# A change to a kernel

A Trainium2 kernel in Tile. Each change is traced through the code before it is run; then its result is given, and at the end why.

## The inputs

From the reference program:

~~~python
D_MODEL = 1024
BATCH = 1
SEQ = 512
DEPTH = 1
CHUNK = 64
Q_BLOCK = 128
A_HEADS = 8
A_HEAD_DIM = D_MODEL // 16
A_WIDTH = A_HEADS * A_HEAD_DIM
POOL_WINDOWS = (2, 4, 8, 16)
POOL_GROUPS = len(POOL_WINDOWS)
POOL_WIDTH = D_MODEL // 4
POOL_GROUP_DIM = POOL_WIDTH // POOL_GROUPS
CONV_WIDTH = D_MODEL // 4
CONV_K = 3
N_BRANCH = 3
MIX_WIDTH = A_WIDTH + POOL_WIDTH + CONV_WIDTH
D_FF = 4 * D_MODEL
RMS_EPS = 1e-6
NEG_INF = -1e30
IN_COLS = 3 * A_WIDTH + A_HEADS + POOL_WIDTH + 3 * CONV_WIDTH + N_BRANCH * D_MODEL
DEPTH_2 = 2
QBLOCK = 128
MAX_STREAM_OFFSET = 4096
D_SSD = D_MODEL
SSD_HEADDIM = 64
SSD_HEADS = D_SSD // SSD_HEADDIM
SSD_GROUPS = 4
D_STATE = 128
SSD_CONV = 4
SSD_CHUNK = CHUNK
D_CONV = D_MODEL
CONF_KERNEL = 31
DIFF_HEADS = 8
DIFF_DK = 64
DIFF_DV = 2 * DIFF_DK
D_ATTN = DIFF_HEADS * DIFF_DV
ROT_DIM = DIFF_DK // 4
ROPE_THETA = 500000.0
EPS = 1e-6
LN_EPS = 1e-5
N_EVEN = (DEPTH_2 + 1) // 2
N_ODD = DEPTH_2 // 2
EVEN_IN = sum(EVEN_SPLITS)
def setup_inputs(seed=0):
    out = dict(first_inputs(seed))
    for name, value in second_inputs(seed + 1).items():
        if name != "x":
            out[name + "_2"] = value
    return out
def setup_inputs(seed=0):
    import zlib
    import numpy as np
    out = dict(_drawn_inputs(seed))
    spreads = {}
    factors = {'g_mix_post': 2.772,
     'g_ff_pre': 2.807,
     'g_ff_post': 2.988,
     'b_f': 64.0,
     'pool_scale': 2.783,
     'a_conv_b_2': 3.073,
     'a_d_skip_2': 3.163,
     'a_dw_b_2': 5.842,
     'a_ln_w_2': 4.495,
     'a_ln_b_2': 8.0,
     'c_q_norm_w_2': 5.778,
     'c_k_norm_w_2': 5.145,
     'c_lq1_2': 4.558,
     'c_lk1_2': 8.0,
     'c_lk2_2': 8.0,
     'c_subln_w_2': 4.233}
    for name, (base, spread) in spreads.items():
        noise = np.random.default_rng([zlib.crc32(name.encode()), seed]).standard_normal(out[name].shape)
        drawn = base * np.exp(spread * noise) if base else spread * noise
        out[name] = __import__('jax').numpy.asarray(drawn.astype(out[name].dtype))
    for name, factor in factors.items():
        out[name] = (out[name] * factor).astype(out[name].dtype)
    return out
~~~

## The kernel

This version passes the check below. Parts that the changes do not touch are left out, as marked.

~~~python
import math
from contextlib import ExitStack
from itertools import chain
import numpy as np
import concourse.bass as bass
import concourse.tile as tile
from concourse import mybir
F32 = mybir.dt.float32
F32R = mybir.dt.float32r
BF16 = mybir.dt.bfloat16
AF = mybir.ActivationFunctionType
ALU = mybir.AluOpType
AX = mybir.AxisListType
P = 128
S = 512
D = 1024
NT = S // P
KB = D // P
NEG = -1e30
RMS_EPS = 1e-6
_COLS = [
    ("c", 8), ("b_ada", 48), ("g_mix_pre", 8), ("g_mix_post", 8), ("g_ff_pre", 8), ("g_ff_post", 8),
    ("pool_scale", 2), ("conv_w", 6), ("a_norm_w", 8), ("a_conv_w", 64), ("a_conv_b", 16), ("a_ssd_norm_w", 8),
    ("a_dw_w", 248), ("a_dw_b", 8), ("a_ln_w", 8), ("a_ln_b", 8), ("c_norm_w", 8), ("c_qn", 1), ("c_kn", 1), ("c_subln_w", 1),
# ... lines 25 to 29 left out
C2 = float(np.float32(0.0019352436065673828))
C3 = 2 * math.pi - C1 - C2
_OFF = {}
_n = 0
for _name, _w in _COLS + _ROWS:
    _OFF[_name] = (_n, _w)
    _n += _w
NCOLS = _n
# ... lines 38 to 43 stand in the diff
SB_E = {"t4": 3, "tc": 7, "ta": 5, "tk": 4, "u": 3, "tl": 3}
SB_O = {"t4": 3, "t2": 6, "ta": 9, "qs": 3, "tk": 2}
NW = 3
LNAT = 5
POOLJ = ()
PX = (1, 2)
PT = ()
PZ = True
WANT = 5.4
TCKW = dict(schedule_with_timeline_sim=True)
class Background:
    def __init__(self):
        self.jobs, self.credit, self.rate = [], 0.0, 0.0
    def add(self, job):
        self.jobs.append(job)
    def keep(self, n):
        while len(self.jobs) > n:
            self.step()
    def step(self):
        if next(self.jobs[0], None) is None:
            self.jobs.pop(0)
    def pump(self, c):
        self.credit += c * self.rate
        while self.credit > 0 and self.jobs:
            self.step()
            self.credit -= 0.66
        self.credit = min(self.credit, 0.0) if not self.jobs else self.credit
BG = Background()
def run(gen):
    for c in gen:
        BG.pump(c)
def fill(gen, want):
    got = 0.0
    while got < want:
        c = next(gen, None)
        if c is None:
            return
        got += c
        BG.pump(c)
def weave(main, filler):
    for want in main:
        fill(filler, want)
class Net:
    def __init__(self, ctx, tc, a):
        self.tc, self.nc, self.a = tc, tc.nc, a
        nc = self.nc
        pool = lambda name, **kw: ctx.enter_context(tc.tile_pool(name=name, bufs=1, **kw))
        self.cp = pool("cp")
        self.wp = pool("wp")
        self.ap = pool("ap")
        self.sm = pool("sm")
        self.dp = pool("dp", space=bass.MemoryType.DRAM)
        self.ctx = ctx
        self.phase_ctx = None
        self.phase(PS_A, SB_A)
        self.setup()
    def mark(self, label):
        ins = self.nc.cur_bb.bb.instructions
        MARKS.append((int(ins[-1].name.split("-")[1]) + 1, label))
    def phase(self, psum, sbuf):
        if self.phase_ctx is not None:
            self.phase_ctx.close()
        self.phase_ctx = self.ctx.enter_context(ExitStack())
        en = self.phase_ctx.enter_context
        self.ps = en(self.tc.tile_pool(name="ps", bufs=1, space=bass.MemoryType.PSUM, reuse_waits="tile"))
        self.tp = en(self.tc.tile_pool(name="tp", bufs=1, reuse_waits="tile"))
        self.psn, self.sbn = psum, sbuf
    def low(self, n=4000):
        return self.tc.high_priority(offset=-n)
    def bank(self, tag="g"):
        return self.ps.tile([P, 512], F32, tag=tag, name=f"ps_{tag}", bufs=self.psn[tag])
    def a8(self, shape, dt=F32, name="a8"):
        return self.ap.tile(shape, dt, tag="a8", name=name, bufs=12)
    def t4(self, shape, dt=F32, name="t4"):
        return self.tp.tile(shape, dt, tag="t4", name=name, bufs=self.sbn["t4"])
    def t2(self, shape, dt=F32, name="t2", tag="t2"):
        return self.tp.tile(shape, dt, tag=tag, name=name, bufs=self.sbn[tag])
    def small(self, n, name, bufs=3):
        return self.sm.tile([P, n], F32, tag=name, name=name, bufs=bufs)
    def col(self, name, i=0, n=1):
        o, w = _OFF[name]
        assert i + n <= w
        return self.cols[:, o + i:o + i + n]
    def setup(self):
# ... lines 128 to 131 left out
        self.ident = kc[:, 0:P]
# ... lines 133 to 142 left out
    def setup2(self):
        nc = self.nc
        nc.gpsimd.tensor_copy(out=self.ident_bf, in_=self.ident)
# ... lines 146 to 148 left out
    def wtile(self, src, nk, ncol, extra=False, pool=False):
# ... lines 150 to 158 left out
        for k0 in range(0, nk, step):
# ... lines 160 to 166 left out
    def split_scaled(self, x, hi, lo, scale, bias=None):
        nc = self.nc
        if bias is None:
            nc.scalar.activation(out=hi, in_=x, func=AF.Copy, scale=scale)
            nc.vector.scalar_tensor_tensor(out=lo, in0=x, scalar=scale, in1=hi.bitcast(F32), op0=ALU.mult, op1=ALU.subtract)
            return
        nc.scalar.activation(out=hi, in_=x, func=AF.Identity, scale=scale, bias=bias)
        full = self.t2(list(x.shape), name="full")
        nc.vector.tensor_scalar(out=full, in0=x, scalar1=scale, scalar2=bias, op0=ALU.mult, op1=ALU.add)
        nc.vector.tensor_tensor(out=lo, in0=full, in1=hi.bitcast(F32), op=ALU.subtract)
    def stack_heads(self, q, k, hp):
        nc = self.nc
        op = slice(64 - hp.start, 128 - hp.start)
        qs = self.t2([P, S], F32R, name="qs", tag="qs")
        ks = self.t4([P, 2, S], F32R, name="ks")
        nc.scalar.activation(out=qs[hp], in_=q[hp], func=AF.Copy)
        nc.vector.tensor_tensor(out=qs[op], in0=q[hp], in1=qs[hp].bitcast(F32), op=ALU.subtract)
        nc.scalar.activation(out=ks[hp, 0], in_=k[hp], func=AF.Copy)
        nc.scalar.activation(out=ks[op, 0], in_=k[hp], func=AF.Copy)
        for half in (hp, op):
            nc.vector.tensor_tensor(out=ks[half, 1], in0=k[hp], in1=ks[hp, 0].bitcast(F32), op=ALU.subtract)
        return qs, ks
# ... lines 189 to 200 left out
    def gemm_t(self, out, ws, act, t, kbs, first=True, last=True):
        for n, kb in enumerate(kbs):
            hi, lo = act[0][kb // 4], act[1][kb // 4]
            wh, wl = ws[n // 4]
            self.mm3(out, hi[:, kb % 4, t * P:(t + 1) * P], lo[:, kb % 4, t * P:(t + 1) * P],
                     wh[:, n % 4], wl[:, n % 4], first and n == 0, last and n == len(kbs) - 1)
            yield 0.65
    def wt2(self, w, c0, base=0, extra=False, pool=False):
        return [self.wtile(w[base + i * 512:base + (i + 1) * 512, c0:c0 + 512], 4, 512, extra and i == 1, pool) for i in range(2)]
    def act_tiles(self, nk=8, name="h"):
        return ([self.a8([P, 4, S], F32R, name=f"{name}_hi") for _ in range(nk // 4)],
                [self.a8([P, 4, S], F32R, name=f"{name}_lo") for _ in range(nk // 4)])
    def rstd(self, ssq, n, eps=RMS_EPS, w=1):
        nc = self.nc
        ms = self.small(w, f"ms{w}")
        nc.vector.tensor_scalar(out=ms, in0=ssq, scalar1=1.0 / n, scalar2=eps, op0=ALU.mult, op1=ALU.add)
        r = self.small(w, f"rs{w}")
        nc.gpsimd.tensor_tensor(out=r, in0=ms, in1=self.neghalf.to_broadcast([P, w]), op=ALU.pow)
        return r
    def norm_pre(self, x):
        nc = self.nc
        ssq = self.small(1, "ssq")
        junk = self.t2([P, D], BF16, name="junk")
# ... lines 224 to 228 left out
    def norm_post(self, xr, t, scol, bcol, act):
        nc = self.nc
        for h in range(2):
            pt = self.bank("p")
# ... lines 233 to 240 left out
    def post_norm(self, ps2, G, xin, xout):
        nc = self.nc
        ssq = self.small(2, "ssq2")
        junk = self.t2([P, D], BF16, name="junk")
# ... lines 245 to 259 left out
    def ada_chunk(self, j, raws=None):
        nc = self.nc
        acc = self.t2([P, 512], name="ada", tag="aa")
        for half in range(2):
            raw = raws[half] if raws else self.ada_raw(j, half)
            for k in range(4):
                sc = self.csilu[:, half * 4 + k:half * 4 + k + 1]
# ... lines 267 to 308 left out
        nc.vector.reciprocal(out=d, in_=d)
# ... lines 310 to 317 left out
    def block1(self):
# ... lines 319 to 341 left out
        for t in range(NT):
            ssq = self.small(1, "ssq")
            junk = self.t2([P, D], BF16, name="junk")
# ... lines 345 to 348 left out
            for hh in range(2):
                pt = self.bank("p")
# ... lines 351 to 396 left out
        pt = self.bank("p")
# ... lines 398 to 433 left out
        outs, sg0 = [], []
        filler = chain(self.pool_mixer(h, br, outs), self.short_conv(h, br), self.pool_out(outs), self.gate_units(h, sg0))
# ... lines 436 to 491 left out
    def gate_units(self, h, sg, jp=0):
        nc, a = self.nc, self.a
        for b in range(3):
            base = 2568 + b * 1024 + jp * 256
            w = self.wtile(a["w_in"][:, base:base + 256], 8, 256)
            if jp == 0 and b == 0:
                st = self.a8([P, 4, S], name="gate_a")
# ... lines 499 to 504 left out
    def attention(self, q, k, v, cum, rows, sel, br):
        nc = self.nc
        its = [(j, e, i) for j in range(4) for e in range(2) for i in range(NT)]
        st = {}
        po, rinv, osb = {}, {}, {}
        heads = {}
        def prep(h):
            j, e = h // 2, h % 2
            heads[h] = self.stack_heads(q[:, j, :], k[:, j, :], slice(e * 64, e * 64 + 64))
        def scores(n):
            j, e, i = its[n]
            h, nk = 2 * j + e, (i + 1) * P
            if e == 0 and i == 0:
                rinv[j] = self.small(8, "rinv", 2)
            sc = self.bank("s")
            qs, ks = heads[h]
            nc.tensor.matmul(sc[:, :nk], sel[:, h:h + 1].to_broadcast([40, P]), rows[0:40, :nk], start=True, stop=False)
            for part in range(2):
                nc.tensor.matmul(sc[:, :nk], qs[:, i * P:nk], ks[:, part, :nk], start=False, stop=False)
            nc.tensor.matmul(sc[:, i * P:nk], self.ident_bf, self.trineg_bf, start=False, stop=True)
            lg = self.t2([P, S], name="lg", tag="ta")
            nm = self.small(1, "nm")
            nc.vector.tensor_reduce(out=nm, in_=sc[:, :nk], axis=AX.X, op=ALU.max, negate=True)
            sm = self.small(1, "sum")
            nc.scalar.activation(out=lg[:, :nk], in_=sc[:, :nk], func=AF.Exp, bias=nm, accum_out=sm)
            nc.vector.reciprocal(out=rinv[j][:, 2 * i + e:2 * i + e + 1], in_=sm)
            st[n] = lg
        def transp(n):
            j, e, i = its[n]
            nk = (i + 1) * P
            lg = st[n]
            pt = self.bank("p")
            for b in range(i + 1):
                nc.tensor.transpose(pt[:, b * P:(b + 1) * P], lg[:, b * P:(b + 1) * P], self.ident)
            pT = self.t2([P, S], name="pT", tag="ta")
            nc.scalar.activation(out=pT[:, :nk], in_=pt[:, :nk], func=AF.Copy)
            st[n] = pT
        def values(n):
            j, e, i = its[n]
            h, pT = 2 * j + e, st.pop(n)
            if e == 0 and i == 0:
                po[j] = self.bank("o")
            oc = (2 * i + e) * 64
            for b in range(i + 1):
                nc.tensor.matmul(po[j][:, oc:oc + 64], pT[:, b * P:(b + 1) * P], v[:, b, h * 64:(h + 1) * 64],
                                 start=(b == 0), stop=(b == i))
            if e == 1 and i == NT - 1:
                o = self.t2([P, 8, 64], name="o", tag="ta")
                nc.vector.tensor_tensor(out=o, in0=po.pop(j).rearrange("p (a d) -> p a d", a=8),
                                        in1=rinv.pop(j).unsqueeze(2).to_broadcast([P, 8, 64]), op=ALU.mult)
                osb[j] = o
        def finish(j):
            o = osb.pop(j)
            pt = self.bank("p")
            for i in range(NT):
                nc.tensor.transpose(pt[:, i * P:(i + 1) * P], o[:, 2 * i:2 * i + 2, :].rearrange("p a d -> p (a d)"), self.ident)
            self.split(pt, br[0][0][:, j, :], br[1][0][:, j, :])
# ... lines 562 to 612 left out
    def short_conv(self, h, br):
        nc, a = self.nc, self.a
        ws = [self.wtile(a["w_in"][:, c0:c0 + 256], 8, 256) for c0 in (1800, 2056, 2312)]
# ... lines 616 to 633 left out
    def feed_forward(self, x1, h2, post):
# ... lines 635 to 643 left out
        def ff1(g):
            ws = [self.wtile(a["w_ff1"][:, g * 512 + i * 256:g * 512 + (i + 1) * 256], 8, 256) for i in range(2)]
# ... lines 646 to 664 left out
        xd = self.dp.tile([S, D], F32, name="x2d")
# ... lines 666 to 669 left out
        def ff2(g):
            ws = [[self.wtile(a["w_ff2"][g * 512:(g + 1) * 512, n * 512:(n + 1) * 512], 4, 512)] for n in range(2)]
# ... lines 672 to 705 left out
    def even(self, xd, ha, anorm):
# ... lines 707 to 710 left out
        def z_chunk(zc, after=()):
# ... lines 712 to 728 left out
        sm = lambda n: ssd[:, ("dt", "da", "cs", "ncs", "ecs", "dte", "etot").index(n), :]
# ... lines 730 to 737 left out
        def glu(j):
# ... lines 739 to 753 left out
            else:
                BG.add(long_conv(j, u))
        done = []
        def conv_done(j):
            done.append(j)
            if len(done) > 1:
                nc.gpsimd.tensor_tensor(out=ssum, in0=cvb(done[0]) if len(done) == 2 else ssum, in1=cvb(j), op=ALU.add)
        def pool_conv(j, ux):
# ... lines 762 to 764 left out
            nc.scalar.activation(out=o, in_=u, func=AF.Identity, scale=tap(30), bias=self.col("a_dw_b", j))
            for k in range(29, -1, -1):
                sh = 30 - k
                v = ux[:, 1 + k % 3, :]
                nc.scalar.activation(out=v[:, :S - sh], in_=u[:, :S - sh], func=AF.Copy, scale=tap(k))
# ... lines 770 to 772 left out
        def long_conv(j, u):
            o = self.bank("c")
            tap = lambda k: hwd[:, k * 8 + j:k * 8 + j + 1]
            nc.scalar.activation(out=o, in_=u, func=AF.Identity, scale=tap(30), bias=self.col("a_dw_b", j))
# ... lines 777 to 780 left out
            nc.scalar.activation(out=cvb(j), in_=o, func=AF.Copy)
            conv_done(j)
        def conv_units(g, outs):
            wx = self.wtile(w[:, 1024 + g * 256:1024 + (g + 1) * 256], 8, 256, pool=g in PX)
            wbc = self.wtile2([w[:, 2048 + g * P:2048 + (g + 1) * P], w[:, 2560 + g * P:2560 + (g + 1) * P]])
            for wt, c, ci in ((wx, 0, 2 * g), (wx, 1, 2 * g + 1), (wbc, 0, 8 + g), (wbc, 1, 12 + g)):
                p = self.bank()
                yield from self.gemm_f(p, wt, c * P, ha, all8)
                src = self.t2([P, S], name="xbc_in", tag="tc")
                nc.scalar.activation(out=src, in_=p, func=AF.Copy)
                o = self.t2([P, S], name="xbc", tag="tc")
                tap = lambda k: self.col("a_conv_w", k * 16 + ci)
                nc.scalar.activation(out=o, in_=p, func=AF.Identity, scale=tap(3), bias=self.col("a_conv_b", ci))
                for k in (2, 1, 0):
                    sh = 3 - k
                    if k == 0 and g in PT:
                        nc.scalar.activation(out=src, in_=src, func=AF.Copy, scale=tap(k))
# ... lines 798 to 800 left out
                nc.scalar.activation(out=o, in_=o, func=AF.Silu)
                outs.append(o)
        def dt_chain():
            pt = self.bank("p")
            for t in range(NT):
                nc.tensor.transpose(pt[:, t * 16:(t + 1) * 16], dF[:, t * P:(t + 1) * P], self.ident[0:16, 0:16])
            dt = sm("dt")
            nc.vector.tensor_tensor(out=v3(dt), in0=v3(pt[:, 0:64]), in1=bc(self.col("a_dt_bias", 0, 16)), op=ALU.add)
            l1 = self.log1p_exp(dt, 64, "tc")
            nc.vector.scalar_tensor_tensor(out=dt, in0=dt, scalar=0.0, in1=l1, op0=ALU.max, op1=ALU.add)
            am = self.small(16, "am", 1)
            nc.scalar.activation(out=am, in_=self.col("a_a_log", 0, 16), func=AF.Exp)
            da = sm("da")
            nc.vector.scalar_tensor_tensor(out=v3(da), in0=v3(dt), scalar=-1.0, in1=bc(am), op0=ALU.mult, op1=ALU.mult)
            yield 15.0
            pc = self.bank("p")
            for t in range(NT):
                sl = slice(t * 16, (t + 1) * 16)
                nc.tensor.matmul(pc[:, sl], self.tri, da[:, sl], start=True, stop=True)
                nc.tensor.matmul(pc[:, 64 + t * 16:80 + t * 16], self.ones, da[:, sl], start=True, stop=True)
            cs, ncs, ecs, dte, etot = sm("cs"), sm("ncs"), sm("ecs"), sm("dte"), sm("etot")
            nc.vector.tensor_copy(out=cs, in_=pc[:, 0:64])
            nc.vector.tensor_scalar(out=ncs, in0=cs, scalar1=-1.0, scalar2=None, op0=ALU.mult)
            nc.vector.tensor_tensor(out=dte, in0=pc[:, 64:128], in1=cs, op=ALU.subtract)
            nc.scalar.activation(out=dte, in_=dte, func=AF.Exp)
            nc.vector.tensor_tensor(out=dte, in0=dte, in1=dt, op=ALU.mult)
            nc.scalar.activation(out=etot, in_=pc[:, 64:128], func=AF.Exp)
            nc.scalar.activation(out=ecs, in_=cs, func=AF.Exp)
            yield 5.0
            pr = self.bank("p")
            for t in range(NT):
                nc.tensor.transpose(pr[0:16, t * P:(t + 1) * P], cs[:, t * 16:(t + 1) * 16], self.ident)
            full = self.t2([16, S], name="csrow_f", tag="tc")
            nc.scalar.activation(out=full, in_=pr[0:16, :], func=AF.Copy)
            nc.gpsimd.memset(rows.bitcast(F32), 0.0)
            nc.scalar.activation(out=rows[0:16], in_=full, func=AF.Copy)
            lo16 = self.t2([16, S], name="csrow_l", tag="tc")
            nc.vector.tensor_tensor(out=lo16, in0=full, in1=rows[0:16].bitcast(F32), op=ALU.subtract)
            nc.scalar.activation(out=rows[32:48], in_=lo16, func=AF.Copy)
        rows = self.t2([48, S], F32R, name="csrow", tag="tl")
        sel = self.sm.tile([48, 16], F32R, name="sel16")
        s32 = self.sm.tile([48, 16], F32, name="s3216")
        nc.sync.dma_start(out=s32, in_=a["sel16"])
        nc.gpsimd.tensor_copy(out=sel, in_=s32)
        def ssd_steps(g, outs, want):
            dt, ncs, ecs, dte, etot = sm("dt"), sm("ncs"), sm("ecs"), sm("dte"), sm("etot")
            x0, x1, bF, cF = outs
            xT = self.t4([P, NT, 256], name="xT")
            for t2 in range(2):
                px = self.bank("p")
                for tt in range(2):
                    t = t2 * 2 + tt
                    for b, xx in enumerate((x0, x1)):
                        nc.tensor.transpose(px[:, tt * 256 + b * P:tt * 256 + (b + 1) * P], xx[:, t * P:(t + 1) * P], self.ident)
                nc.scalar.activation(out=xT[:, t2 * 2:t2 * 2 + 2, :].rearrange("p t n -> p (t n)"), in_=px, func=AF.Copy)
            hd = lambda tl: v3(tl)[:, :, g * 4:(g + 1) * 4].unsqueeze(3).to_broadcast([P, NT, 4, 64])
            h4 = lambda tl: tl.rearrange("p t (h d) -> p t h d", h=4)
            xd = self.t4([P, NT, 256], name="xd")
            nc.gpsimd.tensor_tensor(out=h4(xd), in0=h4(xT), in1=hd(dt), op=ALU.mult)
            xds = self.t4([P, NT, 256], name="xds")
            nc.gpsimd.tensor_tensor(out=h4(xds), in0=h4(xT), in1=hd(dte), op=ALU.mult)
            nc.gpsimd.tensor_tensor(out=h4(xT), in0=h4(xT), in1=self.col("a_d_skip", 4 * g, 4).unsqueeze(1).unsqueeze(3).to_broadcast([P, NT, 4, 64]), op=ALU.mult)
            yield want
            pb = self.bank("p")
            for t in range(NT):
                nc.tensor.transpose(pb[:, t * P:(t + 1) * P], bF[:, t * P:(t + 1) * P], self.ident)
            bT = self.t2([P, NT, P], name="bT", tag="ta")
            nc.scalar.activation(out=bT.rearrange("p t n -> p (t n)"), in_=pb, func=AF.Copy)
# ... lines 869 to 871 left out
            cb = self.t2([P, S], name="cb", tag="ta")
            nc.scalar.activation(out=cb, in_=pcb, func=AF.Copy)
            Es = {}
            def decay(e):
                h = 4 * g + e
                pe = self.bank("p")
                nc.tensor.matmul(pe, sel[:, h:h + 1].to_broadcast([48, P]), rows[0:48, :], start=True, stop=False)
                nc.tensor.matmul(pe, self.ident_bf, self.segneg_bf.unsqueeze(1).to_broadcast([P, NT, P]), start=False, stop=True)
                E = self.t2([P, S], name="E", tag="ta")
                for c in range(NT):
                    nc.scalar.activation(out=E[:, c * P:(c + 1) * P], in_=pe[:, c * P:(c + 1) * P], func=AF.Exp,
                                         bias=ncs[:, c * 16 + h:c * 16 + h + 1])
                nc.gpsimd.tensor_tensor(out=E, in0=E, in1=cb, op=ALU.mult)
                Es[e] = E
            def diag(e):
                E = Es.pop(e)
# ... lines 888 to 904 left out
            def off(c):
                po = self.bank("p")
# ... lines 907 to 937 left out
            ssq = self.small(4, "ssq4")
            junk = self.t2([P, NT, 256], BF16, name="junk", tag="ta")
# ... lines 940 to 944 left out
            def turn():
                for b in range(2):
                    pt = self.bank("p")
                    for c in range(NT):
                        nc.tensor.transpose(pt[:, c * P:(c + 1) * P], xT[:, c, b * P:(b + 1) * P], self.ident)
                    kb = 2 * g + b
                    self.split_scaled(pt, ya[0][kb // 4][:, kb % 4, :], ya[1][kb // 4][:, kb % 4, :], self.col("a_ssd_norm_w", kb))
# ... lines 952 to 959 left out
        def zb_units(jp):
            wz = self.wtile(w[:, 5136 + jp * 256:5136 + (jp + 1) * 256], 8, 256)
            for c in range(2):
# ... lines 963 to 966 left out
                nc.scalar.activation(out=zz, in_=p, func=AF.Silu)
                zbs[j] = zz
        def gated(j):
            zz = zbs.pop(j)
            nc.vector.tensor_tensor(out=zz, in0=zz, in1=cvb(j), op=ALU.mult)
            self.split(zz, yb[0][j // 4][:, j % 4, :], yb[1][j // 4][:, j % 4, :])
# ... lines 973 to 975 left out
        def out_pre():
            ws = self.wt2(wo, 0)
            for t in range(2):
                pre[t] = self.bank()
                yield from self.gemm_t(pre[t], ws, ya, t, range(6), last=False)
            pre["w"] = ws
        cmean = self.cp.tile([P, P], F32, name="cmean")
        nc.vector.memset(cmean, 1.0 / D)
        def ln_steps():
            pm = self.bank("c")
            nc.tensor.matmul(pm, cmean, ssum, start=True, stop=True)
            sqs = self.t2([P, S], name="lnsq", tag="ta")
            for j in range(8):
                nc.vector.tensor_tensor(out=cvb(j), in0=cvb(j), in1=pm, op=ALU.subtract)
                sq = sqs if j == 0 else self.t2([P, S], name="sq", tag="ta")
                nc.scalar.activation(out=sq, in_=cvb(j), func=AF.Square)
# ... lines 992 to 997 left out
            r = self.rstd(pv[:, 0:4], 1, eps=1e-5, w=4)
            dg = self.t2([P, NT, P], name="dgr", tag="ta")
            nc.vector.tensor_tensor(out=dg, in0=self.ident.unsqueeze(1).to_broadcast([P, NT, P]),
                                    in1=r.unsqueeze(2).to_broadcast([P, NT, P]), op=ALU.mult)
# ... lines 1002 to 1005 left out
            rb = self.t2([P, S], name="rb", tag="ta")
            nc.scalar.activation(out=rb, in_=pb, func=AF.Copy)
            yb.extend(self.act_tiles(name="yb"))
            for j in range(8):
                nc.vector.tensor_tensor(out=cvb(j), in0=cvb(j), in1=rb, op=ALU.mult)
                nc.scalar.activation(out=cvb(j), in_=cvb(j), func=AF.Silu, scale=self.col("a_ln_w", j), bias=self.col("a_ln_b", j))
                gated(j)
        self.mark("glu/ssd")
        outs = [[] for _ in range(4)]
        BG.rate = 0.75
        base = chain(glu(0), conv_units(0, outs[0]), glu(1))
        fill(base, 2.0)
        weave(dt_chain(), base)
        run(base)
        base = chain(glu(2), conv_units(1, outs[1]), glu(3))
        weave(ssd_steps(0, outs[0], WANT), base)
        run(base)
        base = chain(glu(4), conv_units(2, outs[2]), glu(5))
        weave(ssd_steps(1, outs[1], WANT), base)
        run(base)
        base = chain(glu(6), z_chunk(1), conv_units(3, outs[3]), glu(7))
        weave(ssd_steps(2, outs[2], WANT * 1.4), base)
        run(base)
        base = chain(*(zb_units(jp) for jp in range(4)), out_pre())
        ln = ln_steps()
        def last_steps():
            for n, want in enumerate(ssd_steps(3, outs[3], 5.2)):
                if n == LNAT:
                    BG.keep(0)
                    next(ln)
                yield want
            yield "end"
            yield from ln
        last = last_steps()
        weave(iter(last.__next__, "end"), base)
        self.mark("aout1")
        x2.extend(self.a8([P, 2, D], name="x2") for _ in range(2))
        for t in range(NT):
            nc.sync.dma_start(out=x2[t // 2][:, t % 2, :], in_=xd[t * P:(t + 1) * P, :])
        def first_half():
            for n in range(2):
                ws = pre["w"] if n == 0 else self.wt2(wo, 512)
                for t in range(NT):
                    if n == 0 and t < 2:
                        p = pre[t]
                        yield from self.gemm_t(p, [(ws[1][0][:, 2:4], ws[1][1][:, 2:4])], ya, t, (6, 7), first=False)
                    else:
                        p = self.bank()
                        yield from self.gemm_t(p, ws, ya, t, all8)
                    xx = x2[t // 2][:, t % 2, n * 512:(n + 1) * 512]
                    nc.vector.tensor_tensor(out=xx, in0=p, in1=xx, op=ALU.add)
        base = chain(base, first_half())
        weave(last, base)
        run(base)
        self.mark("aout2")
        xd3 = self.dp.tile([S, D], F32, name="x3d")
        hc = self.act_tiles(name="hc")
        xr = []
        cnorm = lambda t: self.norm_post(xr[t], t, self.col("c_norm_w", 0, 8), None, hc)
        ws = [self.wt2(wo, n * 512, base=1024, extra=n == 1) for n in range(2)]
        self.phase(PS_A, SB_FF)
        for t in range(NT):
            xx = x2[t // 2][:, t % 2, :]
            for n in range(2):
                p = self.bank("s" if t % 2 else "g")
                run(self.gemm_t(p, ws[n], yb, t, all8))
                nc.vector.tensor_tensor(out=xx[:, n * 512:(n + 1) * 512], in0=p, in1=xx[:, n * 512:(n + 1) * 512], op=ALU.add)
                if t and n == 0:
                    cnorm(t - 1)
            xr.append(self.norm_pre(xx))
            nc.sync.dma_start(out=xd3[t * P:(t + 1) * P, :], in_=xx)
        return xd3, hc, cnorm
    def wtile2(self, srcs):
# ... lines 1079 to 1084 left out
        for k0 in range(0, 8, 4):
            self.split(raw[:, k0:k0 + 4], hi[:, k0:k0 + 4], lo[:, k0:k0 + 4], pool=True)
        return hi, lo
    def odd_consts(self):
# ... lines 1089 to 1113 left out
        for nm in ("q", "k"):
# ... lines 1115 to 1118 left out
            for i, (base, ww) in enumerate(((co, w1), (sn, w2), (co, w2), (sn, w1))):
                nc.vector.tensor_tensor(out=v3(cf[:, i, :]), in0=v3(base), in1=ww, op=ALU.mult)
            self.rot[nm] = cf
        self.qcol = self.small(1, "qcol", 1)
        nc.vector.tensor_scalar(out=self.qcol, in0=self.col("c_qn"), scalar1=0.125, scalar2=None, op0=ALU.mult)
        self.subcol = self.small(1, "subcol", 1)
        nc.vector.tensor_scalar(out=self.subcol, in0=self.col("c_subln_w"), scalar1=1.0 - LAM_INIT, scalar2=None, op0=ALU.mult)
        e = []
        for i in ("1", "2"):
            pr = w12[:, 4 + int(i), :]
            nc.vector.tensor_tensor(out=pr, in0=self.col(f"c_lq{i}", 0, 64), in1=self.col(f"c_lk{i}", 0, 64), op=ALU.mult)
            t = self.small(1, f"lam{i}", 1)
            nc.vector.tensor_reduce(out=t, in_=pr, axis=AX.X, op=ALU.add)
            nc.scalar.activation(out=t, in_=t, func=AF.Exp)
            e.append(t)
        self.nlam = self.small(1, "nlam", 1)
        nc.vector.tensor_tensor(out=self.nlam, in0=e[1], in1=e[0], op=ALU.subtract)
        nc.vector.tensor_scalar(out=self.nlam, in0=self.nlam, scalar1=-LAM_INIT, scalar2=None, op0=ALU.add)
        self.qneg = cp.tile([1, P], BF16, name="qneg")
        nc.vector.memset(self.qneg, 0.0)
        nc.vector.memset(self.qneg[:, 0:64], NEG)
        self.one_bf = cp.tile([1, 64], BF16, name="one_bf")
        nc.vector.memset(self.one_bf, 1.0)
    def odd(self, xd, hc, cnorm):
# ... lines 1143 to 1146 left out
        QB, KB_, VB, GB = 0, 1024, 2048, 3072
        qkv = {}
        def qk_chunk(nm, base, hf, colscale):
            ws = self.wt2(w, base + hf * 512)
            dst = self.a8([P, 4, S], name=nm)
            qkv[nm, hf] = dst
            cf = self.rot[nm]
            def turn(n, t):
                pt = self.bank("p")
                nf = n.rearrange("p m d -> p (m d)")
                for h in range(4):
                    nc.tensor.transpose(pt[:, h * P:(h + 1) * P], nf[:, h * P:(h + 1) * P], self.ident)
                nc.scalar.activation(out=dst[:, :, t * P:(t + 1) * P], in_=pt.rearrange("p (h q) -> p h q", h=4),
                                     func=AF.Copy, scale=colscale)
            late = []
            for t in range(NT):
                p = self.bank()
                yield from self.gemm_t(p, ws, hc, t, all8)
                n = self.t2([P, 8, 64], name="qn")
                p3 = p.rearrange("p (m d) -> p m d", m=8)
                nc.scalar.activation(out=n, in_=p3, func=AF.Square)
                ssq = self.small(8, "ssq8")
                nc.vector.tensor_reduce(out=ssq, in_=n, axis=AX.X, op=ALU.add)
                r = self.rstd(ssq, 64, w=8)
                nc.vector.tensor_tensor(out=n, in0=p3, in1=r.unsqueeze(2).to_broadcast([P, 8, 64]), op=ALU.mult)
                tm = self.t2([P, 256], name="rt", tag="tk").rearrange("p (i m d) -> p i m d", i=4, m=8)
                for i, src in ((0, 0), (1, 1), (2, 1), (3, 0)):
                    nc.gpsimd.tensor_tensor(out=tm[:, i], in0=n[:, :, src * 8:src * 8 + 8],
                                            in1=cf[:, i, t * 8:(t + 1) * 8].unsqueeze(1).to_broadcast([P, 8, 8]), op=ALU.mult)
# ... lines 1176 to 1183 stand in the diff
            while self.late and k:
                f, x = self.late.pop(0)
                f(*x)
                k -= 1
        def plain_chunk(base, hf, func, name, after=None):
            ws = self.wt2(w, base + hf * 512)
            dst = self.a8([P, NT, 512], name=name)
            qkv[name, hf] = dst
            for t in range(NT):
                p = self.bank()
                yield from self.gemm_t(p, ws, hc, t, all8)
                nc.scalar.activation(out=dst[:, t, :], in_=p, func=func)
# ... lines 1196 to 1284 stand in the diff
                    values(m - 3)
                if m - 5 >= 0 and (m - 5) % 4 == 3:
# ... lines 1287 to 1328 stand in the diff
        ctx.enter_context(tc.manual_schedule(engines={mybir.EngineType.PE}))
        net = Net(ctx, tc, a)
        def dump(x):
            if not isinstance(x, list):
                return nc.sync.dma_start(out=a["out"], in_=x)
            for t in range(NT):
                nc.sync.dma_start(out=a["out"][t * P:(t + 1) * P, :], in_=x[t // 2][:, t % 2, :])
        x1, h, post = net.block1()
# ... lines 1337 to 1345 left out
def layout(i):
# ... lines 1347 to 1358 left out
    ident = np.eye(P, dtype=f)
    tri = (ar[:, None] <= ar[None, :]).astype(f)
    trineg = np.where(ar[None, :] > ar[:, None], f(NEG), f(0))
    kc = np.concatenate([ident, tri, trineg, trineg.T], axis=1).astype(f)
# ... lines 1363 to 1383 left out
    d = {"cols": cols, "sel16": sel16, "positions": np.ascontiguousarray(z["positions_2"].reshape(NT, P).T), "kc": kc, "sel": sel, "invc": invc,
         "x": z["x"].reshape(S, D), "w_pool": z["w_pool"].reshape(4, 64, 64)}
# ... lines 1386 to 1404 left out
~~~

## The check

Each version is built for the chip and then run in the instruction-level simulator with its race detector on. The run must end, and the outputs must be finite and agree with the reference within bounds. A version can fail by a data race, a semaphore race, a deadlock, NaN or inf, wrong values, a read of memory that it has not written, or a refusal by the build. The simulator fills memory that was never written with NaN and refuses most reads of bytes that still belong to an earlier tile. Tile gives a tile its slot at its first write; tiles of one tag take their slots in the order in which the code first writes them, while other ready work may be reordered; a deadlock over slots is found when the kernel is built.

## Change 1, to the kernel above

~~~diff
--- before.py
+++ after.py
@@ -38,6 +38,7 @@
 BACC = dict(dynamic_dma_scratch_size=1024)
 MARKS = []
 PS_A = {"g": 2, "s": 3, "p": 2, "o": 1}
+PS_O = {"g": 2, "s": 3, "p": 2, "o": 1}
 PS_E = {"g": 2, "p": 2, "o": 2, "c": 2}
 SB_A = {"t4": 3, "t2": 6, "ta": 9, "qs": 2, "aa": 2}
 SB_FF = {"t4": 4, "t2": 14, "aa": 1}
@@ -1176,8 +1177,10 @@
                 nc.gpsimd.tensor_tensor(out=n[:, :, 0:8], in0=tm[:, 0], in1=tm[:, 1], op=ALU.subtract)
                 nc.gpsimd.tensor_tensor(out=n[:, :, 8:16], in0=tm[:, 2], in1=tm[:, 3], op=ALU.add)
                 late.append((n, t))
-                if len(late) > 2:
-                    turn(*late.pop(0))
+                flush(1)
+                if t >= 2:
+                    self.late.append((turn, late.pop(0)))
+                    flush(1)
             self.late.extend((turn, x) for x in late)
         self.late = []
         def flush(k=99):
@@ -1196,89 +1199,88 @@
                 if after and t == 0:
                     after()
                 flush(1)
-        def attn(hf, oh, want):
-            q, k, v = (qkv[n, hf] for n in ("q", "k", "v"))
-            its = [(hl, i) for hl in range(4) for i in range(NT)]
-            st, po, r1s, osb, heads = {}, {}, {}, {}, {}
-            def prep(n):
-                hl, m = n // 2, n % 2
-                heads[hl, m] = self.stack_heads(q[:, hl, :], k[:, hl, :], slice(m * 64, m * 64 + 64))
-            def scores(n):
-                hl, i = its[n]
-                nk = (i + 1) * P
-                if i == 0:
-                    r1s[hl] = self.small(4, "r1", 2)
-                r1 = r1s[hl]
-                e, s = [], []
-                for m in range(2):
-                    sc = self.bank("s")
-                    qs, ks = heads[hl, m]
-                    for part in range(2):
-                        nc.tensor.matmul(sc[:, :nk], qs[:, i * P:nk], ks[:, part, :nk], start=part == 0, stop=False)
-                    nc.tensor.matmul(sc[:, i * P + 64:nk], self.qneg, self.one_bf, start=False, stop=True)
-                    nm = self.small(1, "nm")
-                    nc.vector.tensor_reduce(out=nm, in_=sc[:, :nk], axis=AX.X, op=ALU.max, negate=True)
-                    et = self.t2([P, S], name="e", tag="ta")
-                    sm = self.small(1, f"sum{m}")
-                    nc.scalar.activation(out=et[:, :nk], in_=sc[:, :nk], func=AF.Exp, bias=nm, accum_out=sm)
-                    e.append(et)
-                    s.append(sm)
-                nc.vector.reciprocal(out=r1[:, i:i + 1], in_=s[0])
-                c = self.small(1, "cmix")
-                nc.vector.reciprocal(out=c, in_=s[1])
-                nc.vector.scalar_tensor_tensor(out=c, in0=c, scalar=s[0], in1=self.nlam, op0=ALU.mult, op1=ALU.mult)
-                nc.vector.scalar_tensor_tensor(out=e[0][:, :nk], in0=e[1][:, :nk], scalar=c, in1=e[0][:, :nk], op0=ALU.mult, op1=ALU.add)
-                st[n] = e[0]
-            def transp(n):
-                hl, i = its[n]
-                nk = (i + 1) * P
-                pt = self.bank("p")
-                for b in range(i + 1):
-                    nc.tensor.transpose(pt[:, b * P:(b + 1) * P], st[n][:, b * P:(b + 1) * P], self.ident)
-                pT = self.t2([P, S], name="pT", tag="ta")
-                nc.scalar.activation(out=pT[:, :nk], in_=pt[:, :nk], func=AF.Copy)
-                st[n] = pT
-            def values(n):
-                hl, i = its[n]
-                pT = st.pop(n)
-                if i == 0:
-                    po[hl] = self.bank("o")
-                for b in range(i + 1):
-                    nc.tensor.matmul(po[hl][:, i * P:(i + 1) * P], pT[:, b * P:(b + 1) * P], v[:, b, hl * P:(hl + 1) * P],
-                                     start=(b == 0), stop=(b == i))
-                if i < NT - 1:
-                    return
-                o = self.t2([P, NT, P], name="o", tag="ta")
-                r1 = r1s.pop(hl)
-                nc.vector.tensor_tensor(out=o, in0=po.pop(hl).rearrange("p (t d) -> p t d", t=NT),
-                                        in1=r1.unsqueeze(2).to_broadcast([P, NT, P]), op=ALU.mult)
-                ssq = self.small(4, "ssq4")
-                junk = self.t2([P, NT, P], BF16, name="junk")
-                for i in range(NT):
-                    nc.scalar.activation(out=junk[:, i, :], in_=o[:, i, :], func=AF.Square, accum_out=ssq[:, i:i + 1])
-                r = self.rstd(ssq, P, w=4)
-                r1s[hl] = r
-                osb[hl] = o
-            def gated(hl):
-                o, r, gt = osb[hl], r1s.pop(hl), qkv["gt", hf]
-                for i in range(NT):
-                    nc.vector.scalar_tensor_tensor(out=o[:, i, :], in0=o[:, i, :], scalar=r[:, i:i + 1],
-                                                   in1=gt[:, i, hl * P:(hl + 1) * P], op0=ALU.mult, op1=ALU.mult)
-            def finish(hl):
-                o = osb.pop(hl)
-                pt = self.bank("p")
-                for i in range(NT):
-                    nc.tensor.transpose(pt[:, i * P:(i + 1) * P], o[:, i, :], self.ident)
-                self.split_scaled(pt, oh[0][0][:, hl, :], oh[1][0][:, hl, :], self.subcol)
+        its = [(hd, i) for hd in range(8) for i in range(NT)]
+        st, po, r1s, osb, heads, o_act = {}, {}, {}, {}, {}, {}
+        def prep(hd, m):
+            heads[hd, m] = self.stack_heads(qkv["q", hd // 4][:, hd % 4, :], qkv["k", hd // 4][:, hd % 4, :], slice(m * 64, m * 64 + 64))
+        def scores(n):
+            hd, i = its[n]
+            nk = (i + 1) * P
+            if i == 0:
+                r1s[hd] = self.small(4, "r1", 2)
+            r1 = r1s[hd]
+            e, s = [], []
+            for m in range(2):
+                sc = self.bank("s")
+                qs, ks = heads[hd, m]
+                for part in range(2):
+                    nc.tensor.matmul(sc[:, :nk], qs[:, i * P:nk], ks[:, part, :nk], start=part == 0, stop=False)
+                nc.tensor.matmul(sc[:, i * P + 64:nk], self.qneg, self.one_bf, start=False, stop=True)
+                nm = self.small(1, "nm")
+                nc.vector.tensor_reduce(out=nm, in_=sc[:, :nk], axis=AX.X, op=ALU.max, negate=True)
+                et = self.t2([P, S], name="e", tag="ta")
+                sm = self.small(1, f"sum{m}")
+                nc.scalar.activation(out=et[:, :nk], in_=sc[:, :nk], func=AF.Exp, bias=nm, accum_out=sm)
+                e.append(et)
+                s.append(sm)
+            nc.vector.reciprocal(out=r1[:, i:i + 1], in_=s[0])
+            c = self.small(1, "cmix")
+            nc.vector.reciprocal(out=c, in_=s[1])
+            nc.vector.scalar_tensor_tensor(out=c, in0=c, scalar=s[0], in1=self.nlam, op0=ALU.mult, op1=ALU.mult)
+            nc.vector.scalar_tensor_tensor(out=e[0][:, :nk], in0=e[1][:, :nk], scalar=c, in1=e[0][:, :nk], op0=ALU.mult, op1=ALU.add)
+            st[n] = e[0]
+        def transp(n):
+            hd, i = its[n]
+            nk = (i + 1) * P
+            pt = self.bank("p")
+            for b in range(i + 1):
+                nc.tensor.transpose(pt[:, b * P:(b + 1) * P], st[n][:, b * P:(b + 1) * P], self.ident)
+            pT = self.t2([P, S], name="pT", tag="ta")
+            nc.scalar.activation(out=pT[:, :nk], in_=pt[:, :nk], func=AF.Copy)
+            st[n] = pT
+        def values(n):
+            hd, i = its[n]
+            pT = st.pop(n)
+            if i == 0:
+                po[hd] = self.bank("o")
+            v, hl = qkv["v", hd // 4], hd % 4
+            for b in range(i + 1):
+                nc.tensor.matmul(po[hd][:, i * P:(i + 1) * P], pT[:, b * P:(b + 1) * P], v[:, b, hl * P:(hl + 1) * P],
+                                 start=(b == 0), stop=(b == i))
+            if i < NT - 1:
+                return
+            o = self.t2([P, NT, P], name="o", tag="ta")
+            nc.vector.tensor_tensor(out=o, in0=po.pop(hd).rearrange("p (t d) -> p t d", t=NT),
+                                    in1=r1s.pop(hd).unsqueeze(2).to_broadcast([P, NT, P]), op=ALU.mult)
+            ssq = self.small(4, "ssq4")
+            junk = self.t2([P, NT, P], BF16, name="junk")
+            for i in range(NT):
+                nc.scalar.activation(out=junk[:, i, :], in_=o[:, i, :], func=AF.Square, accum_out=ssq[:, i:i + 1])
+            osb[hd] = o, self.rstd(ssq, P, w=4)
+        def gated(hd):
+            (o, r), gt, hl = osb[hd], qkv["gt", hd // 4], hd % 4
+            for i in range(NT):
+                nc.vector.scalar_tensor_tensor(out=o[:, i, :], in0=o[:, i, :], scalar=r[:, i:i + 1],
+                                               in1=gt[:, i, hl * P:(hl + 1) * P], op0=ALU.mult, op1=ALU.mult)
+        def finish(hd):
+            o, _ = osb.pop(hd)
+            hf, hl = hd // 4, hd % 4
+            if hf not in o_act:
+                o_act[hf] = self.act_tiles(4, name=f"o{hf}")
+            pt = self.bank("p")
+            for i in range(NT):
+                nc.tensor.transpose(pt[:, i * P:(i + 1) * P], o[:, i, :], self.ident)
+            self.split_scaled(pt, o_act[hf][0][0][:, hl, :], o_act[hf][1][0][:, hl, :], self.subcol)
+        def attn(want):
             N = len(its)
-            prep(0)
-            prep(1)
+            prep(0, 0)
+            prep(0, 1)
             for m in range(N + 6):
                 if m < N:
                     scores(m)
-                    if m // 4 < 3 and m % 4 >= 2:
-                        prep(m // 4 * 2 + m % 4)
-                yield want
+                    if m // 4 < 7 and m % 4 >= 2:
+                        prep(m // 4 + 1, m % 4 - 2)
+                yield want(m)
                 if 0 <= m - 2 < N:
                     transp(m - 2)
                 if 0 <= m - 3 < N:
@@ -1287,42 +1289,37 @@
                     gated((m - 5) // 4)
                 if m - 6 >= 0 and (m - 6) % 4 == 3:
                     finish((m - 6) // 4)
-                yield want
-        kcol = self.col("c_kn")
-        self.mark("in0")
-        run(plain_chunk(VB, 0, AF.Copy, "v", lambda: cnorm(3)))
-        self.phase(PS_A, SB_O)
-        run(qk_chunk("q", QB, 0, self.qcol))
-        run(qk_chunk("k", KB_, 0, kcol))
-        run(plain_chunk(GB, 0, AF.Silu, "gt"))
-        flush()
-        o0 = self.act_tiles(4, name="o0")
-        self.mark("at0")
-        base = chain(qk_chunk("q", QB, 1, self.qcol), qk_chunk("k", KB_, 1, kcol), plain_chunk(VB, 1, AF.Copy, "v"))
-        weave(attn(0, o0, 1.6), base)
-        run(base)
-        flush()
-        o1 = self.act_tiles(4, name="o1")
-        x3 = [self.a8([P, 2, D], name="x3") for _ in range(2)]
-        for t in range(NT):
-            nc.sync.dma_start(out=x3[t // 2][:, t % 2, :], in_=xd[t * P:(t + 1) * P, :])
-        def out_part(act, k0, nk, last=False):
+                yield want(m)
+        x3 = []
+        def out_part(k0, nk, last=False):
+            if not x3:
+                x3.extend(self.a8([P, 2, D], name="x3") for _ in range(2))
+                for t in range(NT):
+                    nc.sync.dma_start(out=x3[t // 2][:, t % 2, :], in_=xd[t * P:(t + 1) * P, :])
             for n in range(2):
                 ws = [self.wtile(wo[k0 * P:(k0 + nk) * P, n * 512:(n + 1) * 512], nk, 512)]
                 for t in range(NT):
                     p = self.bank()
-                    yield from self.gemm_t(p, ws, act, t, range(k0 % 4, k0 % 4 + nk))
+                    yield from self.gemm_t(p, ws, o_act[k0 // 4], t, range(k0 % 4, k0 % 4 + nk))
                     cl = slice(n * 512, (n + 1) * 512)
                     xx = x3[t // 2][:, t % 2, cl]
                     nc.vector.tensor_tensor(out=xx, in0=p, in1=xx, op=ALU.add)
                     if last:
                         nc.sync.dma_start(out=a["out"][t * P:(t + 1) * P, cl], in_=xx)
-        self.mark("at1")
-        base = chain(plain_chunk(GB, 1, AF.Silu, "gt"), out_part(o0, 0, 4))
-        weave(attn(1, o1, 1.2), base)
+        kcol = self.col("c_kn")
+        self.mark("in0")
+        run(plain_chunk(VB, 0, AF.Copy, "v", lambda: cnorm(3)))
+        self.phase(PS_O, SB_O)
+        run(qk_chunk("q", QB, 0, self.qcol))
+        run(qk_chunk("k", KB_, 0, kcol))
+        self.mark("at0")
+        base = chain(plain_chunk(GB, 0, AF.Silu, "gt"), qk_chunk("q", QB, 1, self.qcol), qk_chunk("k", KB_, 1, kcol),
+                     plain_chunk(VB, 1, AF.Copy, "v"), plain_chunk(GB, 1, AF.Silu, "gt"), out_part(0, 4), out_part(4, 3))
+        fill(base, 10.0)
+        weave(attn(lambda m: 1.65 if m < 16 else 3.5 if m < 19 else 1.5 if m < 26 else 1.15 if m < 34 else 2.0), base)
         run(base)
         self.mark("cout2")
-        run(out_part(o1, 4, 4, True))
+        run(out_part(7, 1, True))
 def build(tc, stop=None, **a):
     nc = tc.nc
     with ExitStack() as ctx:
~~~

### Trace

1. The hunks in order.
 - `PS_O` is added, equal to `PS_A`: banks g 2, s 3, p 2, o 1, eight in all.
 - `qk_chunk`: from `t >= 2` each turn goes through `self.late`, with `flush(1)` once or twice per `t`. This touches tag "t2" (`qn`), bank p and the `q`/`k` tiles of tag "a8".
 - `attn` covers eight heads in one loop. `o_act` tiles (a8) are made in `finish`, and `prep` moves to `(m // 4 + 1, m % 4 - 2)`.
 - `out_part` makes `x3` lazily (a8) and reads `o_act[k0 // 4]`.
 - The driver: the two bare `flush()` calls are gone, the chunks after k0 form one `base`, `fill(base, 10.0)` runs ahead of `weave`, and the tail is `out_part(7, 1, True)`.

2. Names and operands. `self.late.append((turn, late.pop(0)))` stores `(turn, (n, t))`, and `f(*x)` calls `turn(n, t)`, so the shapes match. The closure `flush` is bound after `qk_chunk` is defined, but before any generator runs. `osb[hd] = o, self.rstd(...)` is unpacked in `gated` and as `o, _` in `finish`. All engine operands are those of the removed code: the Trainium skill's PSUM page gives the Vector and Scalar engines access to PSUM, and the gpsimd lines use only SBUF tiles. Nothing illegal appears.

3. Slots for heads. `ks` has 3 buffers and `qs` 3. Head 0 takes two; `prep(1,0)` at m=2 takes the third; `prep(1,1)` at m=3 comes after `scores(3)`, the last reader of `heads[0,0]`, so its slot can be freed by work already issued. Middle trip m=14 (head 4) repeats this, and the condition `m // 4 < 7` stops after `prep(7,1)` at m=27. No cycle here.

4. Slots of a8, 12 of them. `hc` holds 4 and v0, q0, k0, gt0 bring it to 8. For the rest, yields must be counted. `gemm_t` yields 0.65 once per block, so each chunk is 4 x 8 = 32 yields. `fill(base, 10.0)` stops at 16 yields, since 15 give 9.75 and 16 give 10.4. For m<16 a want of 1.65 takes 3 yields (1.95), so each m takes 6. Then q1 is first written as slot 9 during k=t=2 of its chunk, o0 (two tiles) at m=9 makes 11, and k1 at yield 89 (m=12) makes 12. v1, at yield 105 (m=14), needs a released slot: q0 and k0 are last read in `prep(3,1)` at m=11, already issued. gt1 at yield 137 (m=18) takes the other. x3 at yield 161 (m=21) follows `values(15)` at m=18 and `gated(3)` at m=20, which end v0 and gt0. o1 at m=25 follows the end of `hc`. The order leaves no slot deadlock.

5. Who writes all of k0 before `prep(0,0)`? The removed `flush()` before `at0` used to issue every pending turn. Running the new queue by hand:
 - q0: t=2 issues turn 0, t=3 issues turn 1, and the end leaves turns 2 and 3 in `self.late`.
 - k0: t=0 issues q turn 2, t=1 issues q turn 3, t=2 issues k turn 0, t=3 issues k turn 1. `self.late.extend(...)` leaves k turns 2 and 3.
 - gt0 in `fill`: its first eight yields are t=0. The ninth `next` evacuates t=0 and `flush(1)` issues k turn 2. Yields 9 to 16 are t=1. The evacuation of t=1 and its `flush(1)`, with k turn 3, run only on the 17th `next`.

6. `fill` returns after the 16th yield, because `got` is 10.4. `weave(attn(...), base)` then starts the generator, whose first lines are `prep(0, 0)` and `prep(0, 1)`, before any further `next` on `base`. `stack_heads` does `nc.scalar.activation(out=ks[hp, 0], in_=k[hp], func=AF.Copy)` with `k = qkv["k", 0][:, 0, :]`, all 512 columns. The write `dst[:, :, t * P:(t + 1) * P]` for t=3 covers columns 384:512 and has not been issued. Could Tile order the read behind it? Dependencies follow the code's order, so the later turn is a write after read and waits for `prep`, not the reverse. The columns read are unwritten in this tile; the slot's bytes there belong to whichever tile had it before. This is certain on every schedule.

7. Does the same occur at head 4? `prep(4,0)` runs at m=14 with 16 + 14 x 6 = 100 yields done. k1 ends at 96; its turns 2 and 3 wait for the flushes at yields 105 and 113 in v1. So columns 256:512 of k1 are also unwritten when read. q1 is complete, its turns 2 and 3 having gone out in k1's t=0 and t=1.

8. Are `o_act` reads late enough? `out_part(0, 4)` starts at yield 161. By the end of m=20 there are 160, so 161 to 163 read heads 0 to 2 and yield 164 (head 3) comes after `finish(3)` in the middle of m=21. That holds exactly. `out_part(4, 3)` starts at yield 193. By the end of m=25 there are 190; at m=26 a want of 1.15 takes 2 yields, so 193 and 194 fall in m=26's second fill. Yield 194 reads head 5 of `o_act[1]`, but `finish(5)` comes at m=29. A further read ahead of its write, later than the others.

9. Banks: `pt`, `sc`, `po` and `p` use their own tags, and each `po[hd]` is read out at `values` of i=3 before the next head's bank is first written. Separate tiles of a bank tag are ordered by Tile; no collision follows from the new order.

10. Ranking. No build refusal or slot cycle was found. The first fault met is `prep(0, 0)` reading columns 384:512 of k0 before `turn` for t=3 is issued; the faults at head 4 and in `out_part(4, 3)` are of the same kind and come later. Because those bytes still hold an earlier tile's data or fill, the simulator should refuse the read, ahead of any comparison of values. The forecast is a failure by a read of memory not written by this tile.

Verdict before the run: it reads memory that it has not written, or goes out of bounds (chance of passing: 4 in 100).

### Result

The version read memory that it had not written, or went out of bounds.

~~~text
RuntimeError: Attempt to read data for sbuf tensor k_9655 (id: 1030) accessed memory that's potentially conflicting with
  - yb_lo_8719 (line 117, 
~~~

## Trying a fix

Steps 5 and 6: `k_9655` is a `k` tile whose slot `yb_lo_8719` held; the message breaks off after "line 117,". `prep` must flush pending turns, which also mends step 7. For step 8, the wants must hold yield 193 back until `finish(6)` at m=33.

~~~diff
--- before.py
+++ after.py
@@ -1203,4 +1203,5 @@
         st, po, r1s, osb, heads, o_act = {}, {}, {}, {}, {}, {}
         def prep(hd, m):
+            flush()
             heads[hd, m] = self.stack_heads(qkv["q", hd // 4][:, hd % 4, :], qkv["k", hd // 4][:, hd % 4, :], slice(m * 64, m * 64 + 64))
         def scores(n):
@@ -1317,5 +1318,5 @@
                      plain_chunk(VB, 1, AF.Copy, "v"), plain_chunk(GB, 1, AF.Silu, "gt"), out_part(0, 4), out_part(4, 3))
         fill(base, 10.0)
-        weave(attn(lambda m: 1.65 if m < 16 else 3.5 if m < 19 else 1.5 if m < 26 else 1.15 if m < 34 else 2.0), base)
+        weave(attn(lambda m: 1.65 if m < 16 else 3.5 if m < 19 else 1.15 if m < 24 else 0.6 if m < 34 else 2.0), base)
         run(base)
         self.mark("cout2")
~~~

`flush()` issues k0's turn 3 before `prep(0, 0)` and k1's turns 2 and 3 before `prep(4, 0)`. Yields now total 148 after m=18, 168 after m=23 and 188 after m=33, so `gt1` ends before `gated(4)` at m=24 and yield 193 falls in m=34. Slots of a8 keep their order. The remaining risk is `wtile` with 3 or 1 blocks, whose body is left out. Chance of passing: 87 in 100.

The patched version passed the check.

The pass bears out the faults named in steps 5 to 8 together; neither hunk was run alone, nor was the version run on a chip. The patch cures the order. "`prep` must flush" is too strong: calls before `prep(0, 0)` and `prep(4, 0)` suffice. Yield 193 reads head 4, ready at m=25; head 6 is yield 195. Given up: `prep(3, 0)` at m=10 pulls q1's turn 3 forward, and `out_part(4, 3)` runs later beside attention.

## Why change 1 failed

The check's statement gives the rule: most reads of bytes that still belong to an earlier tile are refused. The message does not say which half of `k` is meant, but k0's read comes first: `prep(4, 0)` takes the ninth `ks` of a tag with three buffers, whose tiles are first written in code order.

Before the change, `run(plain_chunk(GB, 0, AF.Silu, "gt"))` ended before `attn` began. Its four `flush(1)` calls issued the four pending turns, 2 and 3 of q0 and of k0. Head 4 was protected because the second `attn` began only after q1, k1 and v1 had ended, with v1's four `flush(1)` calls emptying the queue in the same way. The second half's output tiles were protected by `run(out_part(o1, 4, 4, True))` after its attention.

By the same order a chip would read leftovers for keys 384:512 of the first head, giving wrong scores.

The trace in hindsight. The forecast was right. Steps 5 and 6 decided it, and their count holds. One sentence of step 5 is false: the removed `flush()` before `at0` did not issue the pending turns, since the complete gt0 chunk had already emptied the queue; what was lost is that the whole of gt0 ran before `attn`. In the patched version yield 193 comes in the second fill of m=34, after `finish(6)`. The result settles the refusal in step 10; the faults of steps 7 and 8 were not run separately. The counts take `all8`, which is set in left-out lines, as the eight blocks that `wt2` loads.

To carry over. When deferred writes are queued and the work that drained them before their reader is moved or removed, count by hand which queued items have gone out when the consumer's first line runs, and repeat the count for each later consumer paced by yields.
